# A change to a kernel

A Trainium2 kernel in Tile. Each change is traced through the code before it is run; then its result is given, and at the end why.

## The inputs

From the reference program:

~~~python
D_MODEL = 2048
BATCH = 1
SEQ = 256
DEPTH = 2
D_MIX = D_MODEL
GROUP_W = D_MIX // 4
LRU_W = GROUP_W
LRU_BLOCKS = 8
LRU_BLOCK_W = LRU_W // LRU_BLOCKS
LRU_CONV = 4
LRU_C = 8.0
ATT_HEADS = 8
ATT_KV_HEADS = 2
ATT_GROUP = ATT_HEADS // ATT_KV_HEADS
ATT_HEAD_DIM = GROUP_W // ATT_HEADS
ROPE_AXIS = ATT_HEAD_DIM // 2
ROPE_THETA = 10000.0
Q_BLOCK = 128
GRID_W = 64
HY_W = GROUP_W
HY_CONV = 3
HY_ORDER = 2
HY_BANDS = 8
HY_EMB = 2 * HY_BANDS + 1
HY_FFN = 64
HY_TARGET = 1e-2
HY_FAST_DECAY = 0.3
HY_SLOW_DECAY = 1.5
ML_HEADS = 4
ML_HEAD_DIM = GROUP_W // ML_HEADS
ML_CHUNK = 128
D_FF = -(-8 * D_MODEL // 768) * 256
EPS = 1e-6
IN_SIZES = (LRU_W, LRU_W, ATT_HEADS * ATT_HEAD_DIM, ATT_KV_HEADS * ATT_HEAD_DIM, ATT_KV_HEADS * ATT_HEAD_DIM, 3 * HY_W, GROUP_W, GROUP_W, GROUP_W, GROUP_W, 4 * ML_HEADS)
D_IN = sum(IN_SIZES)
kernel_name = 'hybrid_parallel_group_encoder'
~~~

The reference program's inputs, by name, type and shape:

~~~text
x: float32 [1, 256, 2048]
c: float32 [1, 2048]
w_in: float32 [2, 2048, 5392]
b_in: float32 [2, 5392]
w_out: float32 [2, 2048, 2048]
norm_mix_g: float32 [2, 2048]
norm_ffn_g: float32 [2, 2048]
ada_w: float32 [2, 2048, 12288]
ada_b: float32 [2, 12288]
lru_conv_w: float32 [2, 4, 512]
lru_conv_b: float32 [2, 512]
lru_wa: float32 [2, 2, 8, 64, 64]
lru_ba: float32 [2, 2, 512]
lru_wx: float32 [2, 2, 8, 64, 64]
lru_bx: float32 [2, 2, 512]
lru_lambda: float32 [2, 2, 512]
att_q_norm_g: float32 [2, 64]
att_k_norm_g: float32 [2, 64]
hy_conv_w: float32 [2, 3, 1536]
hy_conv_b: float32 [2, 1536]
hy_w1: float32 [2, 17, 64]
hy_b1: float32 [2, 64]
hy_w2: float32 [2, 64, 64]
hy_b2: float32 [2, 64]
hy_w3: float32 [2, 64, 2048]
hy_sin_freq: float32 [2, 64]
hy_decay: float32 [2, 2048]
hy_skip: float32 [2, 2, 512]
ml_norm_g: float32 [2, 512]
ffn_w1: float32 [2, 2048, 5632]
ffn_w3: float32 [2, 2048, 5632]
ffn_w2: float32 [2, 5632, 2048]
final_g: float32 [2048]
~~~

## The kernel

This version passes the check below. Parts that the changes do not touch are left out, as marked.

~~~python
import math
from contextlib import ExitStack
import numpy as np
import concourse.bacc as bacc
import concourse.bass as bass
import concourse.tile as tile
from concourse import mybir
from concourse.bass_utils import run_bass_kernel_spmd
F32 = mybir.dt.float32
F32R = mybir.dt.float32r
AF = mybir.ActivationFunctionType
ALU = mybir.AluOpType
AX = mybir.AxisListType
PSUM = bass.MemoryType.PSUM
P = 128
DEPTH = 2
D = 2048
T = 256
KT = D // P
DFF = 5632
FB = DFF // P
EPS = 1e-6
PARTS = ((0, 15), (15, 30), (30, 44))
BIG = 1e30
_W = dict(b_in=43, nmix=16, nffn=16, ada_b=96, lcw=16, lcb=4, lba=8, lbx=8, lam=8, qg=1, kg=1,
          hcw=36, hcb=12, skip=8, mlg=4, hb1=1, hb2=1, hsf=1, fin=16)
COL = {}
# ... lines 28 to 31 left out
NPAR = _o
_A_X, _A_G, _B_Q, _B_K, _B_V, _C_U, _D_Q, _D_K, _D_V, _D_O, _GATES = (
    0, 512, 1024, 1536, 1664, 1792, 3328, 3840, 4352, 4864, 5376)
def _in_columns():
    c = np.arange(P)
    blocks = []
    for half in range(2):
        for part in range(3):
            for i in range(2):
                blocks.append(_C_U + part * 512 + (half * 2 + i) * P + c)
    for base in (_D_Q, _D_K, _D_V):
        blocks += [base + i * P + c for i in range(4)]
# ... lines 44 to 50 left out
IN_BLOCKS = _in_columns()
GATE_ROWS = np.concatenate([np.arange(4), 32 + np.arange(4), 64 + np.arange(4), 96 + np.arange(4)])
GATE_COLS = np.concatenate([_GATES + np.arange(4), _GATES + 8 + np.arange(4),
                            _GATES + 4 + np.arange(4), _GATES + 12 + np.arange(4)])
def _out_rows():
    r = [1024 + np.arange(1024)]
    for i in range(4):
        r += [512 + 64 * i + np.arange(64), 512 + 64 * (i + 4) + np.arange(64)]
    return np.concatenate(r + [np.arange(512)])
OUT_ROWS = _out_rows()
def _constants():
# ... lines 62 to 84 left out
    col = np.tile(np.arange(64, dtype=f), T // 64)
    rope = np.zeros((P, 512), f)
    perm = np.zeros((P, P), f)
    for p in range(P):
        d = p % 64
        ang = (row if d < 32 else col) * inv[d % 16]
        rope[p, :T] = np.cos(ang)
        rope[p, T:] = np.sin(ang)
        if d % 32 < 16:
            perm[p + 16, p] = -1.0
        else:
            perm[p - 16, p] = 1.0
    c["rope"] = rope
    spread = np.zeros((P, 7, P), f)
    for i in range(5):
        spread[2 * i, i, :64] = 1.0
        spread[2 * i + 1, i, 64:] = 1.0
    c["perm"] = np.concatenate([perm, spread.reshape(P, -1)], axis=1)
    n = np.arange(T)
    fr = np.arange(T)
# ... lines 105 to 133 left out
def _layout(i):
# ... lines 135 to 149 left out
    def cols(v):
        return v.reshape(-1, P).T
    par = np.zeros((P, DEPTH, NPAR), np.float32)
    for l in range(DEPTH):
        def put(name, v):
            par[:v.shape[0], l, COL[name]:COL[name] + v.shape[1]] = v
# ... lines 156 to 163 left out
        put("lcb", cols(a["lru_conv_b"][l]))
        put("lba", cols(a["lru_ba"][l]))
        put("lbx", cols(a["lru_bx"][l]))
        put("lam", cols(a["lru_lambda"][l]))
        put("qg", np.tile(a["att_q_norm_g"][l], 2)[:, None])
        put("kg", np.tile(a["att_k_norm_g"][l], 2)[:, None])
        put("hcw", cols(a["hy_conv_w"][l]))
        put("hcb", cols(a["hy_conv_b"][l]))
        put("skip", cols(a["hy_skip"][l]))
        put("mlg", cols(a["ml_norm_g"][l]))
        put("hb1", a["hy_b1"][l][:, None])
        put("hb2", a["hy_b2"][l][:, None])
        put("hsf", a["hy_sin_freq"][l][:, None])
        put("fin", cols(a["final_g"]))
    o["par"] = par
    lg = np.zeros((DEPTH, P, 2, 2, 4, P), np.float32)
    for k, name in enumerate(("lru_wa", "lru_wx")):
        w = a[name]
        for b in range(8):
            h = 64 * (b % 2)
            lg[:, h:h + 64, k, :, b // 2, h:h + 64] = w[:, :, b].transpose(0, 2, 1, 3)
    o["lru_w"] = lg.reshape(DEPTH, P, 16 * P)
    hw = np.zeros((64, DEPTH, P), np.float32)
    hw[:17, :, :64] = a["hy_w1"].transpose(1, 0, 2)
    hw[:, :, 64:] = a["hy_w2"].transpose(1, 0, 2)
    o["hy_w"] = hw
    w3 = np.zeros((DEPTH, 4, 68, 512), np.float32)
    w3[:, :, :64] = a["hy_w3"].reshape(DEPTH, 64, 4, 512).transpose(0, 2, 1, 3)
    w3[:, 0, 64:] = a["hy_decay"].reshape(DEPTH, 4, 512)
    o["hy_w3"] = w3
    for k, v in _constants().items():
        o["k_" + k] = v
    return {k: np.ascontiguousarray(v) for k, v in o.items()}
IN_LEAD, OUT_LEAD, FFN_LEAD = 4, 5, 3
RATES = ((96 / 29, 32 / 14, 96 / 53), (64 / 29, 32 / 14, 0.0))
class Lazy:
    def __init__(self, n, make):
        self.n, self.make, self.made = n, make, []
    def __len__(self):
        return self.n
    def __getitem__(self, k):
        while len(self.made) <= k:
            self.made.append(self.make(len(self.made)))
        return self.made[k]
class Net:
    NRAW, NHL, NADA = 5, 3, 2
    BUFS = dict(h=16, y=16, p=4, s=11, e=5)
    TAGS = dict(h="h", w3="y", pl="s",
                dft="y", spec="y", sl="y", yc="y", yd="y", yb="y", ya="y", g="y", lr="y", li="y",
                he="s", hz="s", vt="s", hn="s", mask="s", gs="s", bs="s", ve="s", ht="s", hd="s",
                rope="s", perm="s", avt="s", aq="s", lw="s", xc="s", lh="s", lb="s",
                hsq="e", hs="e", ta="e", tb="e", me="e", pe="e", pt="e", lt="e")
    def __init__(self, ctx, tc, d):
        self.tc, self.nc, self.d = tc, tc.nc, d
        self.n = 0
        self.last = None
        e = ctx.enter_context
        self.cp = e(tc.tile_pool(name="cp", bufs=1))
        self.wp = e(tc.tile_pool(name="wp", bufs=self.NHL))
        self.sp = e(tc.tile_pool(name="sp", bufs=1))
        self.tp = e(tc.tile_pool(name="tp", bufs=5))
        self.yp = e(tc.tile_pool(name="yp", bufs=12))
        self.pa = e(tc.tile_pool(name="pa", bufs=3, space=PSUM))
        self.pm = e(tc.tile_pool(name="pm", bufs=5, space=PSUM))
        nc = self.nc
        self.par = self.cp.tile([P, DEPTH, NPAR], F32, name="par")
        nc.sync.dma_start(self.par, d["par"])
        self.ident = self.cp.tile([P, P], F32, name="ident")
        nc.sync.dma_start(self.ident, d["k_ident"])
        self.misc = self.cp.tile([P, 16], F32, name="misc")
        nc.sync.dma_start(self.misc, d["k_misc"])
        self.one = self.misc[:, 0:1]
    def nm(self, s):
        self.n += 1
        return f"{s}_{self.n}"
    def slot(self, s, dt=F32):
        tag = self.TAGS[s]
        return self.sp.tile([P, 512], dt, tag=tag, name=self.nm(s), bufs=self.BUFS[tag])
    def pair(self, s):
        return self.sp.tile([P, 1024], F32, tag="p", name=self.nm(s), bufs=self.BUFS["p"])
    def tmp(self, s, tag="tmp"):
        return self.tp.tile([P, T], F32, tag=tag, name=self.nm(s))
    def mtmp(self, s):
        return self.tmp(s, "mtmp")
    def tiny(self, n, s="v"):
        t = self.yp.tile([P, 20], F32, tag="tiny", name=self.nm(s))
        return t[:, :n]
    def bank(self, s="m"):
        return self.pm.tile([P, 512], F32, tag="m", name=self.nm(s))
    def pc(self, l, name, i=0, n=1):
        c = COL[name] + i
        return self.par[:, l, c:c + n]
    def load(self, dst, src):
        if self.last is None:
            self.nc.sync.dma_start(dst, src)
        else:
            with self.tc.issue_after(self.last):
                self.nc.sync.dma_start(dst, src)
    def weights(self, items):
        self.items = items
        self.n_dma = self.n_split = self.n_use = 0
        self.raw, self.hl = {}, {}
    def _load(self):
        ap, n = self.items[self.n_dma]
        t = self.wp.tile([P, 1024], F32, tag="raw", name=self.nm("raw"), bufs=self.NRAW)
        self.last = self.nc.sync.dma_start(t[:, :n], ap).ins
        self.raw[self.n_dma] = t
        self.n_dma += 1
    def _split(self):
        k = self.n_split
        n = self.items[k][1]
        t = self.raw.pop(k)
        with self.tc.high_priority(offset=1500):
            hi = self.wp.tile([P, 1024], F32R, tag="hi", name=self.nm("hi"))
            lo = self.wp.tile([P, 1024], F32R, tag="lo", name=self.nm("lo"))
            self.nc.scalar.activation(hi[:, :n], t[:, :n], AF.Copy)
            self.nc.vector.tensor_tensor(lo[:, :n], t[:, :n], hi[:, :n].bitcast(F32), ALU.subtract)
        self.hl[k] = (hi, lo)
        self.n_split += 1
    def fetch(self):
        k = self.n_use
        while self.n_dma < min(len(self.items), k + self.NRAW):
            self._load()
        while self.n_split < min(len(self.items), k + self.NHL):
            self._split()
    def next_weights(self):
        k = self.n_use
        self.fetch()
        self.n_use += 1
        return self.hl.pop(k)
    def abank(self):
        return self.pa.tile([P, 512], F32, tag="a", name=self.nm("a"))
    def product(self, banks, acts, m):
        mm = self.nc.tensor.matmul
        nk = len(acts)
        per = 8 // m
        for done in range(0, nk, per):
            use = [acts[done + i] for i in range(min(per, nk - done))]
            for ps in banks:
                hi, lo = self.next_weights()
                for i, a in enumerate(use):
                    for b in range(m):
                        o = ps[:, b * T:(b + 1) * T]
                        c = slice((i * m + b) * P, (i * m + b + 1) * P)
                        first = done + i == 0
                        last = done + i == nk - 1
                        mm(o, hi[:, c], a[:, :T], start=first and b == 0, stop=False, skip_group_check=True)
                        mm(o, hi[:, c], a[:, T:], start=False, stop=False, skip_group_check=True)
                        mm(o, lo[:, c], a[:, :T], start=False, stop=last, skip_group_check=True)
    def products(self, n, lead, acts):
        banks = [self.abank() if i < 3 else self.bank("a") for i in range(lead)]
        self.product(banks, acts, 2)
        yield from banks
        for _ in range(n - lead):
            ps = self.abank()
            self.product([ps], acts, 2)
            yield ps
    def split(self, dst, src):
        self.nc.scalar.activation(dst[:, :T], src, AF.Copy)
        self.nc.vector.tensor_tensor(dst[:, T:], src, dst[:, :T].bitcast(F32), ALU.subtract)
    def ada_init(self, order):
        nc = self.nc
        self.cb = self.cp.tile([P, D], F32, name="cb")
# ... lines 327 to 330 left out
        for i in range(4):
            nc.tensor.matmul(ps[i], self.misc[0:1, 0:1].to_broadcast([1, P]), row[:, i * 512:(i + 1) * 512], start=True, stop=True)
        for i in range(4):
            nc.scalar.activation(self.cb[:, i * 512:(i + 1) * 512], ps[i], AF.Copy)
        self.mod = [self.cp.tile([P, 96], F32, name=f"mod{l}") for l in range(DEPTH)]
        self.acc = [self.cp.tile([P, 96, 2], F32, name=f"acc{l}") for l in range(DEPTH)]
# ... lines 337 to 339 left out
    def ada(self, n, wide=False):
        nc = self.nc
        self.ada_left += n
        while self.ada_left >= 0.999 and self.ada_at < len(self.ada_items):
# ... lines 344 to 348 left out
            else:
                t = self.wp.tile([P, 1024], F32, tag="ada", name=self.nm("ada"), bufs=self.NADA)
# ... lines 351 to 355 left out
            if b // 16 not in (2, 5):
                nc.vector.scalar_tensor_tensor(self.mod[l][:, b:b + 1], self.acc[l][:, b, 0:1], self.acc[l][:, b, 1:2],
                                               self.pc(l, "ada_b", b), ALU.add, ALU.add)
            elif b % 16 == 15:
                m = self.mod[l][:, b - 15:b + 1]
                nc.vector.tensor_tensor(m, self.acc[l][:, b - 15:b + 1, 0], self.acc[l][:, b - 15:b + 1, 1], ALU.add)
                nc.vector.tensor_tensor(m, m, self.pc(l, "ada_b", b - 15, 16), ALU.add)
    def modc(self, l, j, k):
        b = j * 16 + k
        while self.ada_at <= self.ada_items.index((l, b | 15 if j in (2, 5) else b, 1)):
            self.ada(1, wide=l == 0 and j < 2)
        return self.mod[l][:, b:b + 1]
    def rsqrt(self, v, n):
        nc = self.nc
        r, a = self.tiny(n, "r"), self.tiny(n, "a")
        nc.scalar.activation(a, v, AF.Sqrt)
        nc.vector.reciprocal(r, a)
        b, c = self.tiny(n, "b"), self.tiny(n, "c")
        nc.vector.tensor_tensor(b, r, r, ALU.mult)
        nc.vector.scalar_tensor_tensor(b, b, -0.5, v, ALU.mult, ALU.mult)
        nc.vector.scalar_tensor_tensor(c, b, 1.5, r, ALU.add, ALU.mult)
        return c
    def square(self, k):
        nc = self.nc
        if k == 0:
            self.sq = self.cp.tile([P, T], F32, tag="sq", name=self.nm("sq"))
# ... lines 382 to 386 left out
        if k < KT - 2:
            nc.gpsimd.tensor_tensor(self.sq, self.sq, t, ALU.add)
        else:
            self.sqs.append(t)
    def rstd(self):
        nc = self.nc
        ps = self.bank("ss")
        for n, sq in enumerate(self.sqs):
            for tt in range(2):
                nc.tensor.matmul(ps[:, tt:tt + 1], sq[:, tt * P:(tt + 1) * P], self.one, start=n + tt == 0, stop=n == 2,
                                 skip_group_check=True)
        v, r = self.tiny(2), self.tiny(2)
        nc.vector.tensor_scalar(v, ps[:, :2], 1.0 / D, EPS, ALU.mult, ALU.add)
        nc.gpsimd.tensor_tensor(r, v, self.misc[:, 6:8], ALU.pow)
        pb = self.bank("rb")
        for tt in range(2):
            nc.tensor.transpose(pb[:, tt * P:(tt + 1) * P], r[:, tt:tt + 1].to_broadcast([P, P]), self.ident)
        return pb[:, :T]
    def norm(self, l, gname, jsh, jsc):
        nc = self.nc
        rb = self.rstd()
        def make(k):
            sc, sh = self.modc(l, jsc, k), self.modc(l, jsh, k)
            with self.tc.high_priority(offset=50):
                g = self.yp.tile([P, 1], F32, tag="g", name=self.nm("g"))
                nc.vector.scalar_tensor_tensor(g, sc, 1.0, self.pc(l, gname, k), ALU.add, ALU.mult)
                t = self.tmp("h")
                nc.vector.scalar_tensor_tensor(t, self.x[k], g, rb, ALU.mult, ALU.mult)
                h = self.slot("h", F32R)
                nc.scalar.activation(h[:, :T], t, AF.Identity, bias=sh)
                nc.vector.scalar_tensor_tensor(h[:, T:], t, sh, h[:, :T].bitcast(F32), ALU.add, ALU.subtract)
            return h
        return Lazy(KT, make)
    def dft(self):
        k = []
        for i in range(5):
            t = self.slot("dft")
            self.load(t, self.d["k_dft"][:, i])
            k.append(t)
        return k
    def sine(self, ps, b, sf):
        nc = self.nc
        z, n = self.mtmp("z"), self.mtmp("n")
        hi = float(np.float32(2 * math.pi))
# ... lines 431 to 438 left out
        nc.vector.tensor_scalar(z[q], z[q], 3.1415925, -3.1415925, ALU.min, ALU.max)
        h = self.mtmp("sin")
        nc.scalar.activation(h[q], z[q], AF.Sin)
        return h
    def filters(self):
        nc, d = self.nc, self.d
        ft = self.mtmp("feat")
        nc.sync.dma_start(ft[:17, :], d["k_feat"])
        w = self.cp.tile([64, DEPTH, P], F32, name="hw")
        nc.sync.dma_start(w, d["hy_w"])
        h = [ft[:17, :]] * DEPTH
        for c, n, b in ((0, 17, "hb1"), (64, 64, "hb2")):
            for l in range(DEPTH):
                ps = self.bank()
                nc.tensor.matmul(ps[:64, :T], w[:n, l, c:c + 64], h[l], start=True, stop=True)
                h[l] = self.sine(ps[:64, :T], self.pc(l, b), self.pc(l, "hsf"))[:64, :]
        return h
    def spectra(self, h):
# ... lines 457 to 459 left out
        self.kept = nc.dram_tensor("spectra", (DEPTH, 2, 2, 3, P, 512), F32, kind="Internal").ap()
# ... lines 461 to 468 left out
    def third(self, l):
        w3 = [self.slot("w3") for _ in range(4)]
        for q in range(4):
            self.nc.sync.dma_start(w3[q][:68, :], self.d["hy_w3"][l, q])
        dc = w3[0][64:68, :]
        self.nc.scalar.activation(dc, dc, AF.Abs)
        return w3
    def early(self, n):
        self.ada(min(n, 64 - self.ada_at), wide=True)
        k = min(self.ada_at // 4, KT)
        if k:
            self.h0[k - 1]
        if k >= 6 and not self.n_dma:
            self.fetch()
    def spectrum(self, l, o, dft, h2, w3):
        nc = self.nc
        hs = {}
        sq = self.slot("hsq")
        for dr in range(2):
            q = o * 2 + dr
            dec = self.bank()
            nc.tensor.matmul(dec, self.ident[64:68, 64 + q:65 + q].to_broadcast([4, P]), w3[0][64:68, :], start=True, stop=True)
            yield
            for tt in range(2):
                ps = self.bank()
                nc.tensor.matmul(ps, h2[:, tt * P:(tt + 1) * P], w3[q][:64, :], start=True, stop=True)
                e = self.slot("he")
                nc.scalar.activation(e, dec, AF.Exp, scale=self.misc[:, 4 + tt:5 + tt])
                nc.vector.tensor_tensor(e, ps, e, ALU.mult)
                hs[dr, tt] = e
                if dr == 0 and tt == 0:
                    nc.scalar.activation(sq, e, AF.Square)
                else:
                    s = self.slot("hs")
                    nc.scalar.activation(s, e, AF.Square)
                    nc.gpsimd.tensor_tensor(sq, sq, s, ALU.add)
                yield
        pl, mi = {}, {}
        for tt in range(2):
            f, b = hs[0, tt], hs[1, tt]
            m, mn = self.misc[:, 3 - 3 * tt:4 - 3 * tt], self.misc[:, 8 + tt:9 + tt]
            pl[tt], mi[tt] = self.slot("pl"), b
            nc.vector.scalar_tensor_tensor(pl[tt], b, m, f, ALU.mult, ALU.add)
            nc.vector.scalar_tensor_tensor(b, b, mn, f, ALU.mult, ALU.add)
            yield
        def tf(cols, src, tiles):
            ps = self.bank()
            for tt in range(2):
                nc.tensor.matmul(ps, cols(tt), src[tt], start=tt == 0, stop=tt == 1)
            for k, c in tiles:
                for hf in range(2):
                    if (k, hf) not in sl:
                        sl[k, hf] = self.slot("sl")
                    nc.scalar.activation(sl[k, hf][:, c * T:(c + 1) * T], ps[:, hf * T:(hf + 1) * T], AF.Copy)
        sl = {}
        tf(lambda tt: dft[tt][:, 0:P], pl, [(0, 0)])
# ... lines 525 to 535 left out
        for ci in range(4):
            nc.tensor.matmul(ps[:, ci:ci + 1], sq[:, ci * P:(ci + 1) * P], self.one, start=True, stop=True)
        v = self.tiny(4)
        nc.vector.tensor_scalar(v, ps[:, :4], EPS, None, ALU.add)
        self.rs[l][o] = self.rsqrt(v, 4)
        yield
    def spectra_of(self, l, hf):
        s = []
        for o in range(2):
            s.append([self.slot("spec") for _ in range(3)])
            for k in range(3):
                self.load(s[o][k], self.kept[l, hf, o, k])
        return s
    def taps(self, src, dst, w, b, left):
        nc = self.nc
        nc.scalar.activation(dst, src, AF.Identity, bias=b, scale=w[left])
        for j, wj in enumerate(w):
            s = left - j
            if s > 0:
                nc.vector.scalar_tensor_tensor(dst[:, s:], src[:, :T - s], wj, dst[:, s:], ALU.mult, ALU.add)
            elif s < 0:
                nc.vector.scalar_tensor_tensor(dst[:, :s], src[:, -s:], wj, dst[:, :s], ALU.mult, ALU.add)
    def hyena(self, l, hf, pv, dft, spec, rs):
        nc = self.nc
        z = []
        for part in range(3):
            dst = self.slot("hz")
            for ci in range(2):
                ch = part * 4 + hf * 2 + ci
                self.taps(pv[part][:, ci * T:(ci + 1) * T], dst[:, ci * T:(ci + 1) * T],
                          [self.pc(l, "hcw", j * 12 + ch) for j in range(3)], self.pc(l, "hcb", ch), 1)
            z.append(dst)
        cur = z[0]
        for o in range(2):
            pt = self.bank()
            for tt in range(2):
                for ci in range(2):
                    nc.tensor.transpose(pt[:, tt * T + ci * P:tt * T + (ci + 1) * P],
                                        cur[:, ci * T + tt * P:ci * T + (tt + 1) * P], self.ident)
            vt = self.slot("vt")
            nc.scalar.activation(vt, pt, AF.Copy)
            ys = []
            for i in range(2):
                pu = self.bank()
                for c, base in ((0, 0), (1, 2)):
                    for tt in range(2):
                        nc.tensor.matmul(pu[:, c * T:(c + 1) * T], dft[tt][:, (base + i) * P:(base + i + 1) * P],
                                         vt[:, tt * T:(tt + 1) * T], start=tt == 0, stop=tt == 1)
                ta, tb = self.slot("ta"), self.slot("tb")
                s0 = spec[o][0 if i == 0 else 2]
                nc.vector.tensor_tensor(ta, pu, s0, ALU.mult)
                if i == 0:
                    nc.vector.tensor_tensor(tb, pu, spec[o][1], ALU.mult)
                else:
                    v3 = lambda t: t.rearrange("p (a b) -> p a b", a=2)
                    nc.vector.tensor_tensor(v3(tb), v3(pu), v3(s0)[:, ::-1, :], ALU.mult)
                nc.gpsimd.tensor_tensor(ta[:, :T], ta[:, :T], ta[:, T:], ALU.subtract)
                nc.gpsimd.tensor_tensor(tb[:, :T], tb[:, :T], tb[:, T:], ALU.add)
                ys.append((ta, tb))
            py = self.bank()
            nxt = self.slot("hn")
            for ci in range(2):
                o_ = py[:, ci * T:(ci + 1) * T]
                for i in range(2):
                    for c in range(2):
                        nc.tensor.matmul(o_, ys[i][c][:, ci * P:(ci + 1) * P],
                                         dft[3 + i][:, c * T:(c + 1) * T], start=(i, c) == (0, 0), stop=(i, c) == (1, 1))
                n_ = nxt[:, ci * T:(ci + 1) * T]
                nc.scalar.activation(n_, cur[:, ci * T:(ci + 1) * T], AF.Copy, scale=self.pc(l, "skip", o * 4 + hf * 2 + ci))
                k = hf * 2 + ci
                nc.vector.scalar_tensor_tensor(n_, o_, rs[o][:, k:k + 1], n_, ALU.mult, ALU.add)
            nc.vector.tensor_tensor(nxt, nxt, z[1 + o], ALU.mult)
            cur = nxt
        out = []
        for ci in range(2):
            y = self.slot("yc", F32R)
            self.split(y, cur[:, ci * T:(ci + 1) * T])
            out.append(y)
        return out
    def attention(self, l, pq, pkv):
        nc = self.nc
        rope, perm = self.slot("rope"), [self.slot("perm"), self.slot("perm")]
        self.load(rope, self.d["k_rope"])
        for i in range(2):
            self.load(perm[i], self.d["k_perm"][:, i * 512:(i + 1) * 512])
        src = [pq[0][:, :T], pq[0][:, T:], pq[1][:, :T], pq[1][:, T:], pkv[:, :T]]
        pt = self.bank()
        for tt in range(2):
            nc.tensor.transpose(pt[:, tt * P:(tt + 1) * P], pkv[:, T + tt * P:T + (tt + 1) * P], self.ident)
        vt = self.slot("avt")
        nc.scalar.activation(vt[:, :T], pt[:, :T], AF.Copy)
        ps = self.bank()
        for i in range(5):
            sq = self.mtmp("asq")
            nc.scalar.activation(sq, src[i], AF.Square)
            for tt in range(2):
                c = tt * 10 + i * 2
                nc.tensor.matmul(ps[:, c:c + 2], sq[:, tt * P:(tt + 1) * P], self.misc[:, 1:3], start=True, stop=True)
        v = self.tiny(20)
        nc.vector.tensor_scalar(v, ps[:, :20], 1.0 / 64, EPS, ALU.mult, ALU.add)
        r = self.rsqrt(v, 20)
        ps = self.bank()
        for tt in range(2):
            nc.tensor.transpose(ps[:10, tt * P:(tt + 1) * P], r[:, tt * 10:tt * 10 + 10], self.ident)
        rt = self.mtmp("rt")
        nc.scalar.activation(rt[:10, :], ps[:10, :T], AF.Copy)
        rot = []
        for i in (4, 0, 1, 2, 3):
            pb = self.bank()
            nc.tensor.matmul(pb[:, :T], perm[(i + 1) // 4][:10, (i + 1) % 4 * P:((i + 1) % 4 + 1) * P], rt[:10, :],
                             start=True, stop=True)
            q, a = self.slot("aq"), self.mtmp("aa")
            nc.vector.scalar_tensor_tensor(q[:, :T], src[i], self.pc(l, "kg" if i == 4 else "qg"), pb[:, :T],
                                           ALU.mult, ALU.mult)
            pr = self.bank()
            nc.tensor.matmul(pr[:, :T], perm[0][:, :P], q[:, :T], start=True, stop=True)
            nc.vector.tensor_tensor(a, pr[:, :T], rope[:, T:], ALU.mult)
            nc.gpsimd.tensor_tensor(q[:, T:], q[:, :T], rope[:, :T], ALU.mult)
            nc.vector.tensor_tensor(q[:, :T], q[:, T:], a, ALU.add)
            rot.append(q)
        k, qs = rot[0], rot[1:]
        out = []
        for i in range(4):
            half = [slice(hh * 64, hh * 64 + 64) for hh in range(2)]
            sc, pe, pT = [], [], []
            for hh in range(2):
                sc.append(self.bank())
                for qt in range(2):
                    nc.tensor.matmul(sc[hh][:, qt * T:(qt + 1) * T], qs[i][half[hh], qt * P:(qt + 1) * P],
                                     k[half[hh], :T], start=True, stop=True)
            for hh in range(2):
                mx, sm = self.tiny(2), self.tiny(2)
                nc.vector.tensor_reduce(mx, sc[hh].rearrange("p (a b) -> p a b", a=2), AX.X, ALU.max)
                nc.vector.tensor_scalar(mx, mx, -0.125, None, ALU.mult)
                pe.append(self.slot("pe"))
                for qt in range(2):
                    c = slice(qt * T, (qt + 1) * T)
                    nc.scalar.activation(pe[hh][:, c], sc[hh][:, c], AF.Exp, bias=mx[:, qt:qt + 1], scale=0.125,
                                         accum_out=sm[:, qt:qt + 1])
                nc.vector.reciprocal(sm, sm)
                for qt in range(2):
                    c = slice(qt * T, (qt + 1) * T)
                    nc.vector.tensor_scalar(pe[hh][:, c], pe[hh][:, c], sm[:, qt:qt + 1], None, ALU.mult)
            for hh in range(2):
                pb = self.bank()
                for kt in range(2):
                    for qt in range(2):
                        nc.tensor.transpose(pb[:, kt * T + qt * P:kt * T + (qt + 1) * P],
                                            pe[hh][:, qt * T + kt * P:qt * T + (kt + 1) * P], self.ident)
                pT.append(self.slot("pt"))
                nc.scalar.activation(pT[hh], pb, AF.Copy)
            po = self.bank()
            for hh in range(2):
                for kt in range(2):
                    nc.tensor.matmul(po[half[hh], :T], vt[:, kt * P + hh * 64:kt * P + hh * 64 + 64],
                                     pT[hh][:, kt * T:(kt + 1) * T], start=kt == 0, stop=kt == 1)
            y = self.slot("yb", F32R)
            self.split(y, po[:, :T])
            out.append(y)
        return out
    def mlstm(self, l, pq, pk, pv, gates):
        nc = self.nc
        mask = self.slot("mask")
        self.load(mask, self.d["k_mask"])
        a, lf = self.mtmp("ga"), self.mtmp("lf")
        nc.scalar.activation(a, gates, AF.Abs)
        nc.scalar.activation(a, a, AF.Exp, scale=-1.0)
        nc.scalar.activation(a, a, AF.Ln, bias=1.0)
        nc.vector.scalar_tensor_tensor(lf, gates, 0.0, a, ALU.min, ALU.subtract)
        ps = self.bank()
        nc.tensor.matmul(ps[:64, :T], self.ident[64:, 64:], lf[64:, :], start=True, stop=True)
        gs, bs = self.slot("gs"), self.slot("bs")
        h64 = slice(0, 64)
        nc.scalar.activation(bs[h64, T:], ps[:64, :T], AF.Copy)
        b, c, g, m = bs[:, :T], gs[:, :T], gs[:, T:], bs[:, T:]
        f, r = slice(0, 32), slice(32, 64)
        one = self.mtmp("one")
        nc.gpsimd.memset(one, 1.0)
        nc.vector.tensor_tensor_scan(b[f], one[f], m[f], 0.0, ALU.mult, ALU.add)
        nc.vector.tensor_tensor_scan(b[r, ::-1], one[r], m[r, ::-1], 0.0, ALU.mult, ALU.add)
# ... lines 716 to 722 left out
        for tt in range(2):
            for j, s in enumerate((c, m)):
                o = (tt * 2 + j) * 64
                nc.tensor.transpose(ps[:, o:o + 64], s[h64, tt * P:(tt + 1) * P], self.ident[h64, h64])
        ce = self.mtmp("ce")
        nc.scalar.activation(ce, ps[:, :T], AF.Copy)
        ve = {}
        for tt in range(2):
            for hp in range(2):
                pt = self.bank()
                for j in range(2):
                    o = j * T + tt * P
                    nc.tensor.transpose(pt[:, j * P:(j + 1) * P], pv[hp][:, o:o + P], self.ident)
                v = self.slot("ve")
                v3 = v[:, :258].rearrange("p (a b) -> p a b", a=2)
                nc.scalar.activation(v3[:, :, :P], pt[:, :T].rearrange("p (a b) -> p a b", a=2), AF.Copy)
                nc.gpsimd.memset(v3[:, :, P:], 1.0)
                ve[tt, hp] = v
        ht = {}
        ss = self.tiny(8)
        for hp in range(2):
            pp = {}
            for j in range(2):
# ... lines 746 to 748 left out
                for s in range(2):
                    nc.tensor.matmul(st[:, s * T:(s + 1) * T], pk[hp][:, j * T + s * P:j * T + (s + 1) * P],
                                     pq[hp][:, cols], start=True, stop=True)
                for dr in range(2):
                    row = h + 32 * dr
                    gb = self.bank()
                    nc.tensor.matmul(gb[:, :T], self.ident[h64, row:row + 1].to_broadcast([64, P]), g[h64],
                                     start=True, stop=True)
                    e = self.slot("me")
                    w = ((slice(0, 256), slice(0, 256), 0, slice(0, 256)),
                         (slice(256, 384), slice(128, 256), 1, slice(0, 128))) if dr == 0 else (
                        (slice(0, 128), slice(0, 128), 0, slice(384, 512)),
                        (slice(128, 384), slice(0, 256), 1, slice(256, 512)))
# ... lines 762 to 769 left out
            for tt in range(2):
                den, rd = self.tiny(4), self.tiny(4)
                pn = [self.bank(), self.bank()]
                for dr in range(2):
                    for j in range(2):
                        if dr == 0:
                            src = [(0, 0)] if tt == 0 else [(0, 128), (1, 256)]
                        else:
                            src = [(0, 0), (1, 128)] if tt == 0 else [(1, 256)]
                        for n, (s, o) in enumerate(src):
                            nc.tensor.matmul(pn[dr][:, j * 129:j * 129 + 129], pp[j, dr][:, o:o + P],
                                             ve[s, hp][:, j * 129:j * 129 + 129], start=n == 0, stop=n == len(src) - 1)
                    cm = tt * P + 64 + 32 * dr + hp * 2
                    dn = pn[dr][:, :258].rearrange("p (a b) -> p a b", a=2)[:, :, P]
# ... lines 784 to 791 left out
                for j in range(2):
                    o = ht[tt, hp][:, j * P:(j + 1) * P]
                    nc.scalar.activation(o, pn[0][:, j * 129:j * 129 + P], AF.Copy, scale=rd[:, j:j + 1])
                    nc.vector.scalar_tensor_tensor(o, pn[1][:, j * 129:j * 129 + P], rd[:, 2 + j:3 + j], o,
                                                   ALU.mult, ALU.add)
                    s = self.mtmp("hsq")
                    k = tt * 4 + hp * 2 + j
                    nc.scalar.activation(s[:, :P], o, AF.Square, accum_out=ss[:, k:k + 1])
# ... lines 800 to 803 left out
        for hp in range(2):
            pb = self.bank()
            for tt in range(2):
                for j in range(2):
                    o = ht[tt, hp][:, j * P:(j + 1) * P]
                    k = tt * 4 + hp * 2 + j
                    nc.vector.tensor_scalar(o, o, r[:, k:k + 1], None, ALU.mult)
                    nc.tensor.transpose(pb[:, j * T + tt * P:j * T + (tt + 1) * P], o, self.ident)
            hn = self.slot("hd")
            for j in range(2):
                nc.scalar.activation(hn[:, j * T:(j + 1) * T], pb[:, j * T:(j + 1) * T], AF.Copy,
                                     scale=self.pc(l, "mlg", hp * 2 + j))
            out.append(hn)
        return out
    def softplus(self):
        nc = self.nc
        lam = self.cp.tile([P, DEPTH, 8], F32, name="lam")
        x, z, z2, s = (self.cp.tile([P, DEPTH, 8], F32, name=n) for n in ("sx", "sz", "sz2", "ss"))
        for l in range(DEPTH):
            nc.vector.tensor_copy(lam[:, l], self.pc(l, "lam", 0, 8))
        nc.scalar.activation(x, lam, AF.Abs)
        nc.scalar.activation(x, x, AF.Exp, scale=-1.0)
# ... lines 826 to 836 left out
        self.sp4 = self.cp.tile([P, DEPTH, 8], F32, name="sp4")
        self.sp8 = self.cp.tile([P, DEPTH, 8], F32, name="sp8")
        nc.vector.tensor_scalar(self.sp4, s, 4.0, None, ALU.mult)
        nc.vector.tensor_scalar(self.sp8, s, -8.0, None, ALU.mult)
    def rglru(self, l, px):
        nc = self.nc
        wg = [self.slot("lw") for _ in range(4)]
        for i in range(4):
            self.load(wg[i], self.d["lru_w"][l, :, i * 512:(i + 1) * 512])
        xc = []
        for i in range(2):
            t = self.slot("xc")
            for j in range(2):
                k = i * 2 + j
                self.taps(px[i][:, j * T:(j + 1) * T], t[:, j * T:(j + 1) * T],
                          [self.pc(l, "lcw", q * 4 + k) for q in range(4)], self.pc(l, "lcb", k), 2)
            xc.append(t)
        it = [(dr, i, j) for dr in range(2) for i in range(2) for j in range(2)]
        r, gi, th = ({(dr, i): self.slot(n) for dr in range(2) for i in range(2)} for n in ("lr", "li", "lt"))
        def cut(j):
            return slice(j * T, (j + 1) * T)
        for dr in range(2):
            for i in range(2):
                for g, t, bn in ((0, r, "lba"), (1, gi, "lbx")):
                    ps = self.bank()
                    for j in range(2):
                        k = i * 2 + j
                        nc.tensor.matmul(ps[:, cut(j)], wg[g * 2 + dr][:, k * P:(k + 1) * P], xc[i][:, cut(j)],
                                         start=True, stop=True)
                        nc.scalar.activation(t[dr, i][:, cut(j)], ps[:, cut(j)], AF.Sigmoid,
                                             bias=self.pc(l, bn, dr * 4 + k))
        for dr, i, j in it:
            k = dr * 4 + i * 2 + j
            nc.scalar.activation(th[dr, i][:, cut(j)], r[dr, i][:, cut(j)], AF.Tanh, scale=self.sp4[:, l, k:k + 1])
        for dr, i, j in it:
            k = dr * 4 + i * 2 + j
            nc.scalar.activation(r[dr, i][:, cut(j)], r[dr, i][:, cut(j)], AF.Exp, scale=self.sp8[:, l, k:k + 1])
        hs = [None, None]
        for dr in range(2):
            for i in range(2):
                a, s, u = r[dr, i], th[dr, i], gi[dr, i]
                nc.scalar.activation(s, s, AF.Sqrt)
                nc.vector.scalar_tensor_tensor(u, a, 1.0, u, ALU.add, ALU.mult)
                nc.gpsimd.tensor_tensor(s, s, xc[i], ALU.mult)
                nc.vector.tensor_tensor(u, u, s, ALU.mult)
                e = 0 if dr == 0 else T - 1
                nc.vector.memset(a.rearrange("p (a b) -> p a b", a=2)[:, :, e:e + 1], 0.0)
                if dr == 0:
                    hs[i] = self.slot("lh")
                    nc.vector.tensor_tensor_scan(hs[i], a, u, 0.0, ALU.mult, ALU.add)
                else:
                    hb = self.slot("lb")
                    nc.vector.tensor_tensor_scan(hb[:, ::-1], a[:, ::-1], u[:, ::-1], 0.0, ALU.mult, ALU.add)
                    nc.vector.tensor_tensor(hs[i], hs[i], hb, ALU.add)
        return hs
    def gated(self, h, g, s):
        out = []
        for i in range(2):
            self.nc.vector.tensor_tensor(h[i], h[i], g[i], ALU.mult)
            for j in range(2):
                y = self.slot(s, F32R)
                self.split(y, h[i][:, j * T:(j + 1) * T])
                out.append(y)
        return out
    def proj(self, l, h, blk, n, func=AF.Identity, scale=False):
        nc = self.nc
        out = []
        for i in range(n):
            ps = next(self.banks)
            if i % 2 == 0:
                t = self.pair("p")
            o = t[:, i % 2 * 512:i % 2 * 512 + 512]
            for b in range(2):
                c = slice(b * T, (b + 1) * T)
                k = blk + i * 2 + b
                if scale:
                    nc.scalar.activation(o[:, c], ps[:, c], func, bias=self.bqs[:, l, k - 12:k - 11], scale=P ** -0.5)
                else:
                    nc.scalar.activation(o[:, c], ps[:, c], func, bias=self.pc(l, "b_in", k))
            self.ada(self.rate)
            out.append(o)
        return out
    def mixer(self, l, h):
        nc = self.nc
        yc = []
        self.banks = self.products(21, IN_LEAD, h)
        dft = None
        for hf in range(2):
            pv = self.proj(l, h, hf * 6, 3)
            dft = dft or self.dft()
            spec = self.spectra_of(l, hf)
            yc += self.hyena(l, hf, pv, dft, spec, self.rs[l])
        dq = self.proj(l, h, 12, 2, scale=True)
        dk = self.proj(l, h, 16, 2)
        dv = self.proj(l, h, 20, 2)
        ps = self.abank()
        self.product([ps], h, 1)
        gates = self.mtmp("gates")
        nc.scalar.activation(gates, ps[:, :T], AF.Identity, bias=self.pc(l, "b_in", 42))
        hd = self.mlstm(l, dq, dk, dv, gates)
        pq = self.proj(l, h, 24, 2)
# ... lines 938 to 946 left out
    def add_to_stream(self, l, acts, jg, squares, lead):
        for j, ps in enumerate(self.products(8, lead, acts)):
            for b in range(2):
                k = j * 2 + b
                g = self.modc(l, jg, k)
                self.nc.vector.scalar_tensor_tensor(self.x[k], ps[:, b * T:(b + 1) * T], g, self.x[k], ALU.mult, ALU.add)
                if squares:
                    self.square(k)
            self.ada(self.rate)
    def ffn(self, l, h):
        nc = self.nc
        for p, (k0, k1) in enumerate(PARTS):
            self.rate = RATES[l][1 if p == 0 else 2]
            gs = []
            for ps in self.products(k1 - k0, 1 if p else FFN_LEAD, h):
                s = self.tmp("s")
                nc.scalar.activation(s, ps[:, :T], AF.Silu)
# ... lines 964 to 970 left out
    def weight_items(self):
        d, it = self.d, []
        def put(aps, k0, k1, w=256):
            per = 1024 // w
            for k in range(k0, k1, per):
                n = min(per, k1 - k)
                it.extend((ap[:, k:k + n, :].rearrange("p a b -> p (a b)"), n * w) for ap in aps)
        def pairs(aps, lead, k0=0, k1=KT):
            put(aps[:lead], k0, k1)
            for ap in aps[lead:]:
                put([ap], k0, k1)
        for l in range(DEPTH):
# ... lines 983 to 986 left out
            pairs([d["w_out"][l, j] for j in range(8)], OUT_LEAD)
            for p, (k0, k1) in enumerate(PARTS):
                pairs([d["w13"][l, j] for j in range(k0, k1)], 1 if p else FFN_LEAD)
                pairs([d["w2"][l, j] for j in range(8)], 1, k0, k1)
        return it
    def run(self, out):
# ... lines 993 to 996 left out
        xs = self.cp.tile([P, KT, T], F32, name="x")
# ... lines 998 to 1002 left out
        self.weights(self.weight_items())
        self.ada(4, wide=True)
        self.h0 = h = self.norm(0, "nmix", 0, 1)
        self.early(4)
        self.spectra(h2)
        self.bqs = self.cp.tile([P, DEPTH, 4], F32, name="bqs")
        nc.vector.tensor_scalar(self.bqs, self.par[:, :, COL["b_in"] + 12:COL["b_in"] + 16], P ** -0.5, None, ALU.mult)
        self.softplus()
        for l in range(DEPTH):
            h = h or self.norm(l, "nmix", 0, 1)
            self.rate = RATES[l][0]
            y = self.mixer(l, h)
            self.add_to_stream(l, y, 2, True, OUT_LEAD)
            h = self.norm(l, "nffn", 3, 4)
            self.ffn(l, h)
            h = None
        rb = self.rstd()
        for q in range(4):
            t = self.wp.tile([P, 4, T], F32, tag="raw", name=self.nm("o"), bufs=self.NRAW)
            for i in range(4):
                k = q * 4 + i
                nc.vector.scalar_tensor_tensor(t[:, i], self.x[k], self.pc(0, "fin", k), rb, ALU.mult, ALU.mult)
            nc.sync.dma_start(out[:, q * 4:q * 4 + 4], t)
def kernel(**inputs):
    arrays = _layout(inputs)
    nc = bacc.Bacc("TRN2", target_bir_lowering=False, num_devices=1)
    d = {k: nc.dram_tensor("in_" + k, v.shape, F32, kind="ExternalInput").ap() for k, v in arrays.items()}
    out = nc.dram_tensor("out_0", (P, KT, T), F32, kind="ExternalOutput").ap()
    with tile.TileContext(nc, schedule_with_timeline_sim=True) as tc, ExitStack() as ctx:
        Net(ctx, tc, d).run(out)
    r = run_bass_kernel_spmd(nc, [{"in_" + k: v for k, v in arrays.items()}], core_ids=[0])
    return np.ascontiguousarray(r.results[0]["out_0"].transpose(2, 1, 0)).reshape(1, T, D)
~~~

## The check

Each version is built for the chip and then run in the instruction-level simulator with its race detector on. The run must end, and the outputs must be finite and agree with the reference within bounds. A version can fail by a data race, a semaphore race, a deadlock, NaN or inf, wrong values, a read of memory that it has not written, or a refusal by the build. The simulator fills memory that was never written with NaN and refuses most reads of bytes that still belong to an earlier tile. Tile gives a tile its slot at its first write; tiles of one tag take their slots in the order in which the code first writes them, while other ready work may be reordered; a deadlock over slots is found when the kernel is built.

## Change 1, to the kernel above

~~~diff
--- before.py
+++ after.py
@@ -206,12 +206,12 @@
             self.made.append(self.make(len(self.made)))
         return self.made[k]
 class Net:
-    NRAW, NHL, NADA = 5, 3, 2
-    BUFS = dict(h=16, y=16, p=4, s=11, e=5)
+    NRAW, NHL, NADA = 3, 3, 2
+    BUFS = dict(h=16, y=16, p=4, s=11, e=8)
     TAGS = dict(h="h", w3="y", pl="s",
                 dft="y", spec="y", sl="y", yc="y", yd="y", yb="y", ya="y", g="y", lr="y", li="y",
                 he="s", hz="s", vt="s", hn="s", mask="s", gs="s", bs="s", ve="s", ht="s", hd="s",
-                rope="s", perm="s", avt="s", aq="s", lw="s", xc="s", lh="s", lb="s",
+                rope="y", perm="y", aq="y", lw="s", xc="s",
                 hsq="e", hs="e", ta="e", tb="e", me="e", pe="e", pt="e", lt="e")
     def __init__(self, ctx, tc, d):
         self.tc, self.nc, self.d = tc, tc.nc, d
@@ -622,8 +622,9 @@
         pt = self.bank()
         for tt in range(2):
             nc.tensor.transpose(pt[:, tt * P:(tt + 1) * P], pkv[:, T + tt * P:T + (tt + 1) * P], self.ident)
-        vt = self.slot("avt")
-        nc.scalar.activation(vt[:, :T], pt[:, :T], AF.Copy)
+        box = [self.slot("aq") for _ in range(3)]
+        vt = box[0][:, T:]
+        nc.scalar.activation(vt, pt[:, :T], AF.Copy)
         ps = self.bank()
         for i in range(5):
             sq = self.mtmp("asq")
@@ -640,18 +641,17 @@
         rt = self.mtmp("rt")
         nc.scalar.activation(rt[:10, :], ps[:10, :T], AF.Copy)
         rot = []
-        for i in (4, 0, 1, 2, 3):
+        for n, i in enumerate((4, 0, 1, 2, 3)):
             pb = self.bank()
             nc.tensor.matmul(pb[:, :T], perm[(i + 1) // 4][:10, (i + 1) % 4 * P:((i + 1) % 4 + 1) * P], rt[:10, :],
                              start=True, stop=True)
-            q, a = self.slot("aq"), self.mtmp("aa")
-            nc.vector.scalar_tensor_tensor(q[:, :T], src[i], self.pc(l, "kg" if i == 4 else "qg"), pb[:, :T],
-                                           ALU.mult, ALU.mult)
+            q, a = (box[(n + 1) // 2][:, (n + 1) % 2 * T:((n + 1) % 2 + 1) * T] if n else box[0][:, :T]), self.mtmp("aa")
+            nc.vector.scalar_tensor_tensor(q, src[i], self.pc(l, "kg" if i == 4 else "qg"), pb[:, :T], ALU.mult, ALU.mult)
             pr = self.bank()
-            nc.tensor.matmul(pr[:, :T], perm[0][:, :P], q[:, :T], start=True, stop=True)
+            nc.tensor.matmul(pr[:, :T], perm[0][:, :P], q, start=True, stop=True)
             nc.vector.tensor_tensor(a, pr[:, :T], rope[:, T:], ALU.mult)
-            nc.gpsimd.tensor_tensor(q[:, T:], q[:, :T], rope[:, :T], ALU.mult)
-            nc.vector.tensor_tensor(q[:, :T], q[:, T:], a, ALU.add)
+            nc.gpsimd.tensor_tensor(q, q, rope[:, :T], ALU.mult)
+            nc.vector.tensor_tensor(q, q, a, ALU.add)
             rot.append(q)
         k, qs = rot[0], rot[1:]
         out = []
@@ -662,7 +662,7 @@
                 sc.append(self.bank())
                 for qt in range(2):
                     nc.tensor.matmul(sc[hh][:, qt * T:(qt + 1) * T], qs[i][half[hh], qt * P:(qt + 1) * P],
-                                     k[half[hh], :T], start=True, stop=True)
+                                     k[half[hh], :], start=True, stop=True)
             for hh in range(2):
                 mx, sm = self.tiny(2), self.tiny(2)
                 nc.vector.tensor_reduce(mx, sc[hh].rearrange("p (a b) -> p a b", a=2), AX.X, ALU.max)
@@ -882,12 +882,11 @@
                 e = 0 if dr == 0 else T - 1
                 nc.vector.memset(a.rearrange("p (a b) -> p a b", a=2)[:, :, e:e + 1], 0.0)
                 if dr == 0:
-                    hs[i] = self.slot("lh")
-                    nc.vector.tensor_tensor_scan(hs[i], a, u, 0.0, ALU.mult, ALU.add)
+                    hs[i] = s
+                    nc.vector.tensor_tensor_scan(s, a, u, 0.0, ALU.mult, ALU.add)
                 else:
-                    hb = self.slot("lb")
-                    nc.vector.tensor_tensor_scan(hb[:, ::-1], a[:, ::-1], u[:, ::-1], 0.0, ALU.mult, ALU.add)
-                    nc.vector.tensor_tensor(hs[i], hs[i], hb, ALU.add)
+                    nc.vector.tensor_tensor_scan(s[:, ::-1], a[:, ::-1], u[:, ::-1], 0.0, ALU.mult, ALU.add)
+                    nc.vector.tensor_tensor(hs[i], hs[i], s, ALU.add)
         return hs
     def gated(self, h, g, s):
         out = []
~~~

### Trace

1. Hunks in order.
- Hunk 1: `NRAW` goes 5→3 (tag "raw" in `wp`) and tag "e" goes 5→8 slots. `rope`, `perm` and `aq` move from tag "s" to tag "y" (16 slots). The names `avt`, `lh` and `lb` are removed.
- Hunk 2: `vt` becomes `box[0][:, T:]`, where `box` is three "aq" slots.
- Hunk 3: `k` and the four `q` live in halves of `box`. The rope multiply and add run in place.
- Hunk 4: `k[half[hh], :]` replaces `k[half[hh], :T]`.
- Hunk 5: the scans of `rglru` write into `s = th[dr, i]` (name "lt", tag "e"). `hs[i]` is now an "e" tile.

2. Space. A raw tile is 1024×4 = 4096 B per partition, so two fewer free 8192 B. Three more "e" slots of 2048 B take 6144 B. The net change is −2048 B, which cannot cause an overflow.

3. Removed names. `avt`, `lh` and `lb` have no remaining printed user. Lines 938 to 946 of `mixer` and parts of `mlstm` are left out.

4. Box indices, from `box[(n + 1) // 2][:, (n + 1) % 2 * T:...]`.
- n=0: `box[0][:, :T]` (k).
- n=1: `box[1][:, 0:T]`.
- n=2: `box[1][:, T:2T]`.
- n=3: `box[2][:, 0:T]`.
- n=4: `box[2][:, T:2T]`.

`vt` is `box[0][:, T:]`. The six halves are disjoint. The first writes go to box[0] (`vt` copy), then box[1], then box[2]. Reads of `vt[:, kt * P + hh * 64:...+64]` end at column 128+64+64 = 256, inside the 256-wide view that the activation writes. `k[half, :]` is [64, 256] as before.

5. In-place rope. Could the matmul read `q` after GpSimd overwrites it? `matmul(pr, perm, q)` precedes `gpsimd.tensor_tensor(q, q, rope...)` in code, so Tile records a write-after-read edge. `a` derives from `pr`, and the final value is q·cos + rot(q)·sin as before. The GpSimd operands are all SBUF, and the overlap is exact, not shifted. The values are unchanged.

6. In-place scans. `s` is last read by `tensor_tensor(u, u, s, ALU.mult)`, before the scan writes `s`. The scan's inputs are `a` and `u`. For dr=1, `th[1, i]` is distinct from `hs[i] = th[0, i]`, so the final add is right. The reversed output `s[:, ::-1]` has the form of the old `hb[:, ::-1]`, on a full [P, 512] tile.

7. Tag "e" in `rglru`. Four "lt" tiles are live together. `th[0,0]` and `th[0,1]` now live until `gated` has read them, and `th[1,*]` until the add. With 8 slots, four remain for other "e" tiles. Attention holds two "pe" and two "pt" per head pair, so 4+4 = 8 fits even with `hs` kept across it.

8. Tag "y" during attention. The question is whether live tiles exceed 16. `OUT_ROWS` orders the output projection as yc, yd (rows 1024–2047), yb, ya. All of these are read only by `add_to_stream`, after `mixer` returns.
- `yc`: 2 per `hf`, 4 in all, held.
- `dft` (5) and `spec` (6 per half) are released after the second `hyena`. That peak is 5+6+4 = 15 and is unchanged.
- `mixer` runs `mlstm`, then `pq = self.proj(l, h, 24, 2)`, so attention follows mlstm.
- `yd`: 4 tiles from `gated(hd, ...)`, whose call is left out.

Attention now adds rope 1, perm 2, box 3 and yb 4, which is 10.

9. Worst case, with `yd` written before attention: 4+4+1+2+3 = 14 before any `yb`. `rope` and `perm[0]` are last read at n=4 of the rotation loop. `perm[(i + 1) // 4]` uses perm[1] for i=4 and i=3, and i=3 is the last trip. All three are released when that loop ends, and the loop needs no further "y" tile. That leaves 4+4+3 = 11, and four `yb` bring it to 15 ≤ 16. box[1] is released after heads i=0,1. No slot cycle forms.

10. Tag "y" in `rglru`. "lr" and "li" give 8 tiles. All four `r` and four `gi` are written before the Tanh phase, but each pair's release needs only that pair's chain. The passing code copes with this count, and the change leaves it alone.

To resolve the count: if yc, yd and yb were all live, 12+8 = 20 > 16. The Tanh on `th[0,0]` needs only `r[0,0]`, but ScalarE's Exp and Sqrt could be reordered, so the printed lines do not fix the order. The likelier reading is that one of `yd` or `yb` is produced after `rglru`, giving 8+8 = 16. The deciding lines, 938 to 946, are left out.

11. The two orders, tested against the new tiles.
- Order A, attention then `rglru`, with `yd` later: yc 4 + yb 4 + lr/li 8 = 16. `box`, `rope` and `perm` are dead once attention ends, and attention depends on nothing in `rglru`. The lr/li writes simply wait.
- Order B, `rglru` then attention: lr/li are released after the scans. The held tiles are yc 4 and yd 4, plus ya 4 if `gated` ran first, which makes 12. Adding rope, perm and box gives 18, and box[1] could not be placed while `rope` is held, which would deadlock.

The printed line after `mlstm` projects `pq` from block 24, the attention queries. `OUT_ROWS` puts ya last. The enlargement of "e" is not needed in order A, but it does no harm there. The printed lines favour attention before `rglru`.

12. `NRAW = 3`. `fetch` loads up to k+3 and splits up to k+`NHL` = k+3. Every `self.raw.pop(k)` finds its tile, because the loads run first and both bounds are equal. At k=0, items 0–2 are loaded and split. At k=1, item 3 needs a raw slot, which is freed by the split of item 0 into hi/lo slot 0. Its split needs the hi/lo slot of item 0, freed by item 0's matmuls. The chain only points backward.

The wide branch of `ada` may use the "raw" tag and is left out. Such tiles would be read at once by their own reduction. The four final output tiles rotate through 3 slots, each freed by its store.

13. Early loads. `self.load(rope, ...)` sits on the sync queue behind `self.last`. It needs "y" slots freed by `dft` and `spec`, whose readers need only earlier weights. The loads hold 3 slots, with 11 in use, so the queue is not blocked in a cycle.

14. Weighing. No certain fault appears in values, indices, space or engine legality. The possible fault is a slot deadlock on tag "y", or on the sync queue with 3 raw slots, and both hang on unprinted lines. The riskiest new access is the GpSimd overwrite of `q`, closed by the preceding `matmul(pr[:, :T], perm[0][:, :P], q, ...)` and its write-after-read edge. The "y" peak of 15 against 16 closes the slot count. The forecast is a pass, with deadlock as the runner-up.

Verdict before the run: it passes the check (chance of passing: 66 in 100).

### Result

The version passed the check.

## Why change 1 passed

A near version deadlocked:

~~~text
DeadlockException: Deadlock detected!
Tile ya_931_4855 (needed by I-4856, InstActivation from kernel.py::322) is waiting for a slot of tag 'y' of pool 'sp' (bufs=16); all of that tag's slots are held by lr_838_4198, ya_928_4845, ya_929_4848, ya_930_4852, yb_754_3752, yb_768_3800, yb_782_3848, yb_796_3896, yc_402_1664, yc_403_1667, yc_471_2071, yc_472_2074, yd_924_4831, yd_925_4834, yd_926_4838, yd_927_4841.
Tile hi_986_5345 (needed by I-5347, InstActivation from kernel.py::279) is waiting for a slot of tag 'hi' of pool 'wp' (bufs=3); all of that tag's slots are held by hi_977_5255, hi_980_5285, hi_983_5315.
[cut]
~~~

From that version to this one:

~~~diff
--- before.py
+++ after.py
@@ -646,5 +646,5 @@
             nc.tensor.matmul(pb[:, :T], perm[(i + 1) // 4][:10, (i + 1) % 4 * P:((i + 1) % 4 + 1) * P], rt[:10, :],
                              start=True, stop=True)
-            q, a = box[(n + 1) // 2][:, (n + 1) % 2 * T:((n + 1) % 2 + 1) * T] if n else box[0][:, :T], self.mtmp("aa")
+            q, a = (box[(n + 1) // 2][:, (n + 1) % 2 * T:((n + 1) % 2 + 1) * T] if n else box[0][:, :T]), self.mtmp("aa")
             nc.vector.scalar_tensor_tensor(q, src[i], self.pc(l, "kg" if i == 4 else "qg"), pb[:, :T], ALU.mult, ALU.mult)
             pr = self.bank()
@@ -883,9 +883,9 @@
                 nc.vector.memset(a.rearrange("p (a b) -> p a b", a=2)[:, :, e:e + 1], 0.0)
                 if dr == 0:
-                    hs[i] = a
-                    nc.vector.tensor_tensor_scan(a, a, u, 0.0, ALU.mult, ALU.add)
+                    hs[i] = s
+                    nc.vector.tensor_tensor_scan(s, a, u, 0.0, ALU.mult, ALU.add)
                 else:
-                    nc.vector.tensor_tensor_scan(a[:, ::-1], a[:, ::-1], u[:, ::-1], 0.0, ALU.mult, ALU.add)
-                    nc.vector.tensor_tensor(hs[i], hs[i], a, ALU.add)
+                    nc.vector.tensor_tensor_scan(s[:, ::-1], a[:, ::-1], u[:, ::-1], 0.0, ALU.mult, ALU.add)
+                    nc.vector.tensor_tensor(hs[i], hs[i], s, ALU.add)
         return hs
     def gated(self, h, g, s):
~~~

Tag "y" has 16 slots, and the change most easily breaks there. The message lists four each of yc, yb and yd and three ya as holders, with a fourth ya waiting. These 16 tiles are the inputs of the output projection, likely all held until `add_to_stream`, whose argument is built in left-out lines. At the end of `mixer` no other tile may hold a "y" slot.

The near version set `hs[i] = a`, and `a` is `r[dr, i]`, named "lr", tag "y". That tile lives until `gated`, whose call for "ya" is in the left-out lines, has split both halves of `h[i]`, and the last split needs a new "y" slot. The message counts `lr_838_4198` + 3 ya + 4 yb + 4 yc + 4 yd = 16, so `ya_931_4855` waits for ever. The rule comes from the code and the message: a tile holds its slot until its last access, read or write, has finished, so a tile whose own source holds the only slot that could come free never gets one. Tile found the cycle while building, so no program reached a chip.

This version has `hs[i] = s`, the "lt" tile of tag "e" (8 slots), so every "lr" tile is released after its scan. The passing kernel was protected the same way: "lh" had tag "s". The chip is not run.

The trace in hindsight. Steps 6 and 7 decided it: `hs[i]` moves to tag "e". The trace never counted the tightest point, the 16 output tiles at the end of `mixer`. Step 14 is false in "The "y" peak of 15 against 16": the peak is 16 of 16, by the message's holders and by step 11's yc 4 + yb 4 + lr/li 8. Steps 8 to 11 guessed at left-out lines of `mixer`. The names yc_402, yb_754, lr_838, yd_924, ya_928 settle the order as attention, `rglru`, then `yd`; step 9's 15 counts a `yd` not yet written, so the count there is 11. Step 13's "11 in use" counts the same `yd`; yc 4, rope 1 and perm 2 make 7. Step 8's "5+6+4 = 15" is also too high: the last two `yc` are split only after the last reads of `dft` and `spec` in `hyena`, and `hyena` never reads `dft[2]`, whose slot is free once its load has finished, so that count is 4+6+2 = 12. The pass settles step 12's doubt over `NRAW = 3`.

To carry over. When a result is moved into a reused tile, look up that tile's tag and extend its life to the last reader of the result. Then count the tag's live tiles at the point where that reader allocates from the same tag.
